# A change to a kernel

A Trainium2 kernel in Tile. Each change is traced through the code before it is run; then its result is given, and at the end why.

## The inputs

From the reference program:

~~~python
D_MODEL = 1024
BATCH = 1
SEQ = 512
DEPTH = 2
D_MIX = D_MODEL
FOX_HEADS = 8
FOX_HEAD_DIM = 64
FOX_WIDTH = FOX_HEADS * FOX_HEAD_DIM
Q_BLOCK = 128
S5_WIDTH = D_MIX - FOX_WIDTH
S5_GROUP = 16
S5_GROUPS = S5_WIDTH // S5_GROUP
S5_STATE = 64
EVEN_IN = 3 * FOX_WIDTH + FOX_HEADS + S5_WIDTH
MLSTM_HEADS = 8
MLSTM_HEAD_DIM = D_MIX // MLSTM_HEADS
MLSTM_CHUNK = 64
CONV_WIDTH = 4
ODD_IN = 4 * D_MIX + 2 * MLSTM_HEADS
N_GROUPS = 4
EXPERTS_PER_GROUP = 4
N_EXPERTS = N_GROUPS * EXPERTS_PER_GROUP
EXPERT_TOP_K = 2
D_EXPERT = 256
DN_ALPHA = (2 * DEPTH) ** 0.25
DN_BETA = (8 * DEPTH) ** -0.25
N_EVEN = (DEPTH + 1) // 2
N_ODD = DEPTH // 2
LN_EPS = 1e-5
kernel_name = 'fox_s5_mlstm_hmoe_deepnorm_trunk'
~~~

The reference program's inputs, by name, type and shape:

~~~text
x: float32 [1, 512, 1024]
ln_g: float32 [2, 2, 1024]
ln_b: float32 [2, 2, 1024]
even_w_in: float32 [1, 1024, 2056]
fox_f_bias: float32 [1, 8]
s5_a_re: float32 [1, 32, 64]
s5_a_im: float32 [1, 32, 64]
s5_log_dt: float32 [1, 32]
s5_b_re: float32 [1, 32, 64, 16]
s5_b_im: float32 [1, 32, 64, 16]
s5_c_re: float32 [1, 32, 16, 64]
s5_c_im: float32 [1, 32, 16, 64]
s5_d: float32 [1, 32, 16]
s5_w_glu: float32 [1, 512, 512]
s5_b_glu: float32 [1, 512]
even_w_out: float32 [1, 1024, 1024]
odd_w_in: float32 [1, 1024, 4112]
mlstm_conv_w: float32 [1, 4, 2048]
mlstm_conv_b: float32 [1, 2048]
mlstm_i_bias: float32 [1, 8]
mlstm_f_bias: float32 [1, 8]
odd_w_out: float32 [1, 1024, 1024]
moe_w_group: float32 [2, 1024, 4]
moe_b_group: float32 [2, 4]
moe_w_expert: float32 [2, 4, 1024, 4]
moe_b_expert: float32 [2, 4, 4]
moe_w_gate: float32 [2, 16, 1024, 256]
moe_w_up: float32 [2, 16, 1024, 256]
moe_w_down: float32 [2, 16, 256, 1024]
~~~

## The kernel

This version passes the check below. Parts that the changes do not touch are left out, as marked.

~~~python
from contextlib import ExitStack
import numpy as np
import concourse.bass as bass
import concourse.tile as tile
from concourse import mybir
from concourse.masks import make_identity
F32 = mybir.dt.float32
F32R = mybir.dt.float32r
BF16 = mybir.dt.bfloat16
I32 = mybir.dt.int32
AF = mybir.ActivationFunctionType
ALU = mybir.AluOpType
AX = mybir.AxisListType
PSUM = bass.MemoryType.PSUM
DRAM = bass.MemoryType.DRAM
ALPHA = 4.0 ** 0.25
EPS = 1e-5
MAGIC = 12582912.0
LOG2E = 1.4426950408889634
TWO_PI = 6.283185307179586
S5_AT = 1, 1, 2
QK_AT = 1, 3
NLAST = 2
def _f(x):
    return float(np.float32(x))
def _parts(value, bits):
    out = []
    rest = value
    for b in bits[:-1]:
        m = np.floor(np.log2(abs(rest)))
        q = 2.0 ** (b - 1 - m)
        p = np.round(rest * q) / q
        out.append(float(p))
        rest -= p
    out.append(_f(rest))
    return out
LN2_P = _parts(0.6931471805599453, (12, 24))
PI2_P = _parts(TWO_PI, (9, 9, 24))
class Trunk:
    def __init__(self, ctx, tc, I, out, dbg=None, stop=None):
        self.tc, self.nc, self.I, self.out = tc, tc.nc, I, out
# ... lines 42 to 47 left out
        def pool(name, bufs=1, **kw):
            return ctx.enter_context(tc.tile_pool(name=name, bufs=bufs, **kw))
# ... lines 50 to 54 left out
    BUFS = {"raw": 1, "raw2": 1, "wh": 2, "wl": 2, "x8": 4, "ca": 2, "s2": 9, "a": 9,
            "t": 5, "pt": 8, "xr": 4}
    def t(self, tag, shape, dtype=F32):
        self.n += 1
        return self.sp.tile(shape, dtype, tag=tag, bufs=self.BUFS[tag], name=f"{tag}_{self.n}")
    def sm(self, tag, shape, dtype=F32, bufs=2):
        self.n += 1
        return self.sp.tile(shape, dtype, tag=tag, bufs=bufs, name=f"{tag}_{self.n}")
    def p(self, tag, shape, dtype=F32):
        self.n += 1
        return self.ps.tile(shape, dtype, tag=tag, bufs=2,
                            name=f"{tag}_{self.n}")
    def D(self, name, ap):
        if name in self.dbg:
            self.nc.sync.dma_start(self.dbg[name], ap)
    def consts(self):
        nc, cp, I = self.nc, self.cp, self.I
        self.s5prm = cp.tile([128, 3, 32], F32, name="s5prm")
        nc.gpsimd.dma_start(self.s5prm, I["s5p"])
        self.ident = cp.tile([128, 128], F32, name="ident")
        make_identity(nc, self.ident)
        self.identb = cp.tile([128, 128], BF16, name="identb")
# ... lines 77 to 81 left out
        self.maskqk = cp.tile([128, 128], BF16, name="maskqk")
# ... lines 83 to 87 left out
        self.maskjt = cp.tile([128, 128], BF16, name="maskjt")
# ... lines 89 to 93 left out
        self.tri = cp.tile([128, 128], BF16, name="tri")
        nc.vector.tensor_copy(self.tri, tr)
        self.onesb = cp.tile([128, 128], BF16, name="onesb")
# ... lines 97 to 103 left out
        self.sel = cp.tile([128, 2, 8], F32R, name="sel")
        nc.vector.tensor_copy(self.sel, sl)
        self.onesr = cp.tile([128, 1], F32R, name="onesr")
        nc.vector.tensor_copy(self.onesr, self.onesb[:, 0:1])
        self.ones = cp.tile([128, 1], F32, name="ones")
        nc.gpsimd.memset(self.ones, 1.0)
        self.nhalf = cp.tile([128, 1], F32, name="nhalf")
        nc.gpsimd.memset(self.nhalf, -0.5)
        self.sgn2 = cp.tile([128, 1], F32, name="sgn2")
        nc.gpsimd.memset(self.sgn2[0:64], 1.0)
        nc.gpsimd.memset(self.sgn2[64:128], -1.0)
        self.low = cp.tile([128, 5, 4, 4], BF16, name="low")
# ... lines 116 to 118 left out
        self.eoff = cp.tile([128, 16], F32, name="eoff")
        nc.gpsimd.iota(self.eoff, pattern=[[1, 16]], base=0, channel_multiplier=0,
                       allow_small_or_imprecise_dtypes=True)
        self.rover = cp.tile([128, 4], F32, name="rover")
        nc.gpsimd.iota(self.rover, pattern=[[128, 4]], base=2048, channel_multiplier=1,
                       allow_small_or_imprecise_dtypes=True)
        self.rgap = cp.tile([128, 4], F32, name="rgap")
        nc.vector.tensor_scalar(self.rgap, self.rover, -1.0, 2560.0, op0=ALU.mult, op1=ALU.add)
        self.iota1 = cp.tile([128, 128], F32, name="iota1")
        nc.gpsimd.iota(self.iota1, pattern=[[1, 128]], base=1, channel_multiplier=0,
                       allow_small_or_imprecise_dtypes=True)
        self.yd = self.dr.tile([2561, 1024], F32, name="yd")
        self.yo = [self.dr.tile([6145, 512], F32, name=f"yo{i}") for i in range(2)]
        self.cd = self.dr.tile([8192, 16], F32, name="cd")
        self.co = self.dr.tile([8192, 16], F32, name="co")
        self.xr = [None] * 4
    def router_consts(self):
        nc, cp = self.nc, self.cp
# ... lines 137 to 142 left out
        self.rw = cp.tile([128, 2, 8, 20], F32, name="rw")
        self.rs = cp.tile([128, 2, 20], F32, name="rs")
        self.rb = cp.tile([128, 2, 20], F32, name="rb")
# ... lines 146 to 157 left out
    def zero_rows(self, i):
# ... lines 159 to 169 left out
        if i < NLAST:
            nc.sync.dma_start(last[:, 2 * i:2 * i + 2, :], z[:, None, :].to_broadcast([128, 2, 512]))
    def split(self, h, l, src, scale=None, eng=None):
        nc = self.nc
        if scale is None:
            a = nc.scalar.copy(h, src)
            b = (eng or nc.vector).tensor_sub(l, src, h.bitcast(F32))
            return a, b
        else:
            nc.scalar.activation(h, src, AF.Copy, scale=scale)
            nc.vector.scalar_tensor_tensor(l, src, scale, h.bitcast(F32),
                                           op0=ALU.mult, op1=ALU.subtract)
    def prefetch(self, shape, *a, **kw):
        self.ahead.append(self.load_piece(shape, *a, fresh=True, **kw))
    def load_piece(self, shape, htag="wh", ltag="wl", rtag="raw", eng=None, fresh=False, chunks=None, at=None, deps=None):
        nc = self.nc
        if self.ahead and not fresh:
            return self.ahead.pop(0)
        src = self.I["w"][self.piece_i if at is None else at]
        self.piece_i += at is None
        if rtag == "a":
            n = shape[1] // 2
            raws = [self.t("a", [128, 1024]) for _ in range(2)]
            for i, raw in enumerate(raws):
                nc.sync.dma_start(raw, src[:, i * 1024:(i + 1) * 1024])
            h = self.t(htag, shape, F32R)
            l = self.t(ltag, shape, F32R)
            for i, raw in enumerate(raws):
                cs = np.s_[:, i * n:(i + 1) * n, :]
                self.split(h[cs], l[cs], raw.rearrange("p (a b) -> p a b", a=n), eng=eng)
            return h, l
        raw = self.t(rtag, [128, 2048])
        h = self.t(htag, shape, F32R)
        l = self.t(ltag, shape, F32R)
        rv = raw.rearrange("p (a b) -> p a b", a=shape[1])
        if chunks is None:
            nc.sync.dma_start(raw, src)
            for ins, d in zip(self.split(h, l, rv, eng=eng), deps or ()):
                if d is not None:
                    self.after(ins, [d])
        else:
            sv = src.rearrange("p (a b) -> p a b", a=shape[1])
            n = shape[1] // 4
            for c in range(4):
                cs = np.s_[:, c * n:(c + 1) * n, :]
                nc.sync.dma_start(rv[cs], sv[cs])
                chunks(c)
                self.split(h[cs], l[cs], rv[cs])
        return h, l
    def mm3(self, ps, a, b, first, last, ai, bi):
        nc = self.nc
        aH, aL = a
        bH, bL = b
        nc.tensor.matmul(ps, lhsT=aH[ai], rhs=bH[bi], start=first, stop=False)
        nc.tensor.matmul(ps, lhsT=aH[ai], rhs=bL[bi], start=False, stop=False)
        nc.tensor.matmul(ps, lhsT=aL[ai], rhs=bH[bi], start=False, stop=last)
    def load_ln(self, i):
        nc = self.nc
        g = self.t("a", [128, 1024])
        nc.sync.dma_start(g, self.I["ln"][2 * i:2 * i + 1, :].to_broadcast([128, 1024]))
        b = self.t("a", [128, 1024])
        nc.sync.dma_start(b, self.I["ln"][2 * i + 1:2 * i + 2, :].to_broadcast([128, 1024]))
        return g, b
    def rstd(self, ve):
        rs = self.sm("lnrs", [128, 1])
        self.last_pow = self.nc.gpsimd.tensor_tensor(rs, ve, self.nhalf, op=ALU.pow)
        return rs
    def ln_stats(self, y):
        V = self.nc.vector
        st = self.sm("lnst", [128, 2, 6])
        for i in range(2):
            V.bn_stats(st[:, i, :], y[:, i * 512:(i + 1) * 512])
        mv = self.sm("lnmv", [128, 2])
        V.bn_aggr(mv, st)
        ve = self.sm("lnve", [128, 1])
        V.tensor_scalar(ve, mv[:, 1:2], EPS, None, op0=ALU.add)
        return mv[:, 0:1], self.rstd(ve)
    def ln_apply(self, y, gb, mu, rs):
        V = self.nc.vector
        g, b = gb
        V.scalar_tensor_tensor(y, y, mu, g, op0=ALU.subtract, op1=ALU.mult)
        V.scalar_tensor_tensor(y, y, rs, b, op0=ALU.mult, op1=ALU.add)
    def ln_sums(self, y, s, gb):
        nc = self.nc
        V = nc.vector
        g, b = gb
        mu = self.sm("lnmu", [128, 1], bufs=4)
        V.tensor_scalar(mu, s[:, 0:1], s[:, 1:2], -1.0 / 1024, op0=ALU.add, op1=ALU.mult)
        yield
        q = self.sm("lns", [128, 1], bufs=4)
        junk = self.t("t", [128, 1024], BF16)
        self.last_act = nc.scalar.activation(junk, y, AF.Square, bias=mu, accum_out=q)
        V.scalar_tensor_tensor(y, y, mu, g, op0=ALU.add, op1=ALU.mult)
        ve = self.sm("lnve", [128, 1])
        V.tensor_scalar(ve, q, 1.0 / 1024, EPS, op0=ALU.mult, op1=ALU.add)
        rs = self.rstd(ve)
        yield
        self.last_ln = V.scalar_tensor_tensor(y, y, rs, b, op0=ALU.mult, op1=ALU.add)
        yield
    def proj_T(self, w, cols, x):
        ps = self.p("pj", [128, 512])
        for k in range(8):
            self.mm3(ps, w, (x[k // 4][0], x[k // 4][1]), k == 0, k == 7,
                     np.s_[:, k, cols], np.s_[:, k % 4, :])
        return ps
    def proj_tok(self, x, evac, eng=None):
        w = self.load_piece([128, 8, 256], eng=eng)
        for tp in range(2):
            ps = self.p("pj", [128, 2, 256])
            for i in range(2):
                tb = 2 * tp + i
                for k in range(8):
                    self.mm3(ps[:, i, :], x[k // 4], w, k == 0, k == 7,
                             np.s_[:, k % 4, tb * 128:(tb + 1) * 128], np.s_[:, k, :])
            evac(tp, ps)
            yield
    def gate_rows(self, w, x, m):
        ps = self.p("sm", [m, 512])
        for k in range(8):
            self.mm3(ps, w, x[k // 4], k == 0, k == 7, np.s_[:, k, :], np.s_[:, k % 4, :])
        return ps
    def small_w(self, name, m):
        nc = self.nc
        raw = self.t("t", [128, 8 * 40])
        nc.sync.dma_start(raw[:, :8 * m], self.I[name])
        h = self.t("pt", [128, 8, 40], F32R)
        l = self.t("pt", [128, 8, 40], F32R)
        self.split(h[:, :, :m], l[:, :, :m], raw[:, :8 * m].rearrange("p (a b) -> p a b", a=8))
        return h[:, :, :m], l[:, :, :m]
    def log_sigmoid(self, z):
        nc = self.nc
        ab = self.t("t", [8, 512])
        nc.vector.scalar_tensor_tensor(ab, z, -1.0, z, op0=ALU.mult, op1=ALU.min)
        e = self.t("t", [8, 512])
        nc.scalar.activation(e, ab, AF.Exp)
        ln = self.t("t", [8, 512])
        nc.scalar.activation(ln, e, AF.Ln, bias=1.0)
        nc.vector.scalar_tensor_tensor(z, z, 0.0, ln, op0=ALU.min, op1=ALU.subtract)
        return z
    def row_pair(self, src, name):
        nc = self.nc
        r = self.t("t", [128, 512], F32R)
        nc.gpsimd.memset(r.bitcast(F32), 0.0)
        nc.scalar.activation(r[0:8], src, AF.Copy, scale=-1.0)
        nc.vector.scalar_tensor_tensor(r[32:40], src, -1.0, r[0:8].bitcast(F32),
                                       op0=ALU.mult, op1=ALU.subtract)
        return r
    def mixer0(self):
        nc = self.nc
        x = [(self.t("x8", [128, 4, 512], F32R), self.t("x8", [128, 4, 512], F32R)) for _ in range(2)]
        raw = [self.t("ca", [128, 4, 512]) for _ in range(2)]
        def load_x(c):
            for i in (2 * c, 2 * c + 1):
                q, k = i // 4, i % 4
                nc.sync.dma_start(raw[q][:, k, :], self.I["xT"][q][:, k, :])
                sp = self.split(x[q][0][:, k, :], x[q][1][:, k, :], raw[q][:, k, :])
                if i == 0:
                    self.first_x = sp[1]
        ud = [self.dr.tile([8, 128, 64], F32, name=f"ud{b}") for b in range(4)]
        for half in range(2):
            if half == 0:
                w = self.load_piece([128, 8, 256], chunks=load_x)
            else:
                w = self.load_piece([128, 8, 256], rtag="a", eng=nc.gpsimd)
            for c in range(2):
                ps = self.proj_T(w, np.s_[c * 128:(c + 1) * 128], x)
# ... lines 336 to 355 left out
            def evac_v(tp, ps):
                vt = self.t("a", [128, 2, 2, 256], F32R)
                self.split(vt[:, 0], vt[:, 1], ps)
                vv.append(vt)
            list(self.proj_tok(x, evac_v))
            v.append(vv)
        self.ca = (self.t("ca", [128, 4, 512], F32R), self.t("ca", [128, 4, 512], F32R))
# ... lines 363 to 366 left out
        for pr in range(4):
# ... lines 368 to 370 left out
            for slot, last_att in enumerate(self.fox_pair(pr, x, v, cneg)):
                if slot:
                    atts.append(last_att)
                if slot == S5_AT[0]:
                    yt.append(next(st[pr]))
                if slot == S5_AT[1] and pr < 3:
                    next(st[pr + 1])
                if slot == S5_AT[2] and pr < 2:
                    next(st[pr + 2])
        self.D("y5", yt[0][0])
# ... lines 381 to 384 left out
    def fox_pair(self, pr, x, v, cneg):
        nc = self.nc
        w = self.load_piece([128, 8, 256])
        qT = self.t("a", [128, 2, 512], F32R)
        self.split(qT[:, 0, :], qT[:, 1, :], self.proj_T(w, np.s_[0:128], x), scale=0.125)
        kT = self.t("a", [128, 2, 512], F32R)
        self.split(kT[:, 0, :], kT[:, 1, :], self.proj_T(w, np.s_[128:256], x))
        yield
        for hh in range(2):
# ... lines 394 to 396 left out
            P = []
# ... lines 398 to 428 left out
    def s5_tmp(self, shape=(128, 32), dtype=F32):
        return self.sm("s5t", list(shape), dtype, bufs=11)
# ... lines 431 to 457 left out
    def s5_params(self):
        nc, I, T, cp = self.nc, self.I, self.s5_tmp, self.cp
        V = nc.vector
        prm = self.s5prm
        are, aim, ldt = prm[:, 0, :], prm[:, 1, :], prm[:, 2, :]
        box, at = self.t("raw2", [128, 2048]), [0]
        def keep(n=None):
            m = 32 * (n or 1)
            at[0] += m
            v = box[:, at[0] - m:at[0]]
            return v if n is None else v.rearrange("p (a b) -> p a b", a=n)
# ... lines 469 to 471 left out
        V.tensor_tensor(ad, are, dt, op=ALU.mult)
        ph = T()
        V.tensor_tensor(ph, aim, dt, op=ALU.mult)
# ... lines 475 to 477 left out
        V.tensor_scalar(n, n, MAGIC, None, op0=ALU.subtract)
# ... lines 479 to 481 left out
        V.tensor_scalar(x, ph, 0.5, None, op0=ALU.mult)
        x2 = T()
        V.tensor_tensor(x2, x, x, op=ALU.mult)
# ... lines 485 to 487 left out
        def horner(coefs):
            q = T()
            V.tensor_scalar(q, x2, coefs[-1], None, op0=ALU.mult)
            for c in coefs[-2:0:-1]:
                V.scalar_tensor_tensor(q, q, c, x2, op0=ALU.add, op1=ALU.mult)
            return q
# ... lines 494 to 496 left out
        V.scalar_tensor_tensor(sh, sq, 1.0, x, op0=ALU.add, op1=ALU.mult)
        ch = T()
        V.tensor_scalar(ch, cq, 1.0, None, op0=ALU.add)
        co = T()
        V.tensor_tensor(co, sh, sh, op=ALU.mult)
        V.tensor_scalar(co, co, -2.0, 1.0, op0=ALU.mult, op1=ALU.add)
        si = T()
        V.scalar_tensor_tensor(si, sh, 2.0, ch, op0=ALU.mult, op1=ALU.mult)
        ss = T()
        V.tensor_scalar(ss, si, sgn2, -1.0, op0=ALU.mult, op1=ALU.mult)
        PR, PI = keep(9), keep(9)
# ... lines 508 to 512 left out
        V.tensor_tensor(lim, mag, si, op=ALU.mult)
# ... lines 514 to 516 left out
        V.tensor_tensor(den, are, are, op=ALU.mult)
        d2 = T()
        V.tensor_tensor(d2, aim, aim, op=ALU.mult)
        V.tensor_tensor(den, den, d2, op=ALU.add)
        V.reciprocal(den, den)
        ZR, ZI = keep(), keep()
        a1, a2 = T(), T()
        V.tensor_tensor(a1, num, are, op=ALU.mult)
        V.tensor_tensor(a2, lim, aim, op=ALU.mult)
        V.tensor_tensor(a1, a1, a2, op=ALU.add)
        V.tensor_tensor(ZR, a1, den, op=ALU.mult)
        V.tensor_tensor(a1, lim, are, op=ALU.mult)
        V.tensor_tensor(a2, num, aim, op=ALU.mult)
        V.tensor_tensor(a1, a1, a2, op=ALU.subtract)
        V.scalar_tensor_tensor(ZI, a1, sgn2, den, op0=ALU.mult, op1=ALU.mult)
# ... lines 532 to 548 left out
        V.tensor_tensor(R8, mag, mag, op=ALU.mult)
        V.tensor_tensor(R8, R8, R8, op=ALU.mult)
        V.tensor_tensor(R8, R8, R8, op=ALU.mult)
# ... lines 552 to 559 left out
        CS = []
        for i in range(2):
            C_, S_ = keep(9), keep(9)
# ... lines 563 to 575 left out
    def s5_batch(self, b, ud):
        nc, I, s5 = self.nc, self.I, self.s5
        V, G = nc.vector, nc.gpsimd
        E = V if b == 0 else G
# ... lines 580 to 595 left out
        def outer(out, tr, ti, m1, m2):
            sh = [128, 4, 8, 16]
            for h in range(2):
                g4 = slice(h * 4, h * 4 + 4)
                o = out[:, g4]
                t2 = self.t("pt", sh)
                E.tensor_tensor(o, tr[:, :, g4].rearrange("p s g -> p g s")[:, :, :, None].to_broadcast(sh),
                                m1[:, g4, None, :].to_broadcast(sh), op=ALU.mult)
                V.tensor_tensor(t2, ti[:, :, g4].rearrange("p s g -> p g s")[:, :, :, None].to_broadcast(sh),
                                m2[:, g4, None, :].to_broadcast(sh), op=ALU.mult)
                V.tensor_tensor(o, o, t2, op=ALU.add)
        def rows(x):
            return x.rearrange("p g s c -> p g (s c)")
# ... lines 609 to 611 left out
        WT = self.t("xr", [128, 8, 128])
# ... lines 613 to 617 left out
        CP = self.t("xr", [128, 8, 8, 16])
# ... lines 619 to 623 left out
        TT = self.t("xr", [128, 8, 128])
        last = G.memset(TT, 0.0)
        for q in range(2):
# ... lines 627 to 631 left out
            KT = self.t("pt", [16, 4, 128])
# ... lines 633 to 636 left out
        U = self.t("s2", [128, 8, 64])
        nc.sync.dma_start(U, ud.rearrange("s (c g) j -> (s c) g j", g=8))
        C = self.t("s2", [128, 8, 64])
        S = self.t("s2", [128, 8, 64])
# ... lines 641 to 647 left out
        self.after(G.tensor_tensor(v4(t1), lo(c0), hi(c1), op=ALU.mult), [last] if b == 0 else [])
# ... lines 649 to 660 left out
        V.tensor_tensor(t1, C, bp, op=ALU.mult)
        V.tensor_tensor(t2, S, sw, op=ALU.mult)
        V.tensor_tensor(t1, t1, t2, op=ALU.subtract)
# ... lines 664 to 668 left out
        XH = self.t("s2", [128, 8, 64])
        G.memset(XH[:, :, 0:1], 0.0)
        V.tensor_tensor(t1, C, t2, op=ALU.mult)
        V.tensor_tensor(sw, S, sw, op=ALU.mult)
# ... lines 673 to 679 left out
        yd = self.dr.tile([8, 128, 64], F32, name=f"yd5_{b}")
# ... lines 681 to 687 left out
        V.tensor_scalar(q, q, 0.044715, 1.0, op0=ALU.mult, op1=ALU.add)
        G.tensor_tensor(q, q, yt, op=ALU.mult)
        nc.scalar.activation(q, q, AF.Tanh, scale=0.7978845608028654)
        V.scalar_tensor_tensor(yt, q, 1.0, yt, op0=ALU.add, op1=ALU.mult)
# ... lines 692 to 694 left out
    def glu(self, yt, dep):
# ... lines 696 to 699 left out
        self.after(nc.vector.tensor_scalar(bg, bg, 0.5, None, op0=ALU.mult), [dep])
        out = []
        for ct in range(4):
# ... lines 703 to 707 left out
            th = self.t("t", [128, 512])
            nc.scalar.activation(th, ps, AF.Tanh, scale=0.25, bias=bg[:, ct:ct + 1])
            nc.vector.scalar_tensor_tensor(th, th, 1.0, yt[ct][0], op0=ALU.add, op1=ALU.mult)
            h = self.t("s2", [128, 512], F32R)
# ... lines 712 to 714 left out
            lv = l.rearrange("p (j s) -> p j s", s=8)
            nc.scalar.activation(hv, tv, AF.Copy, scale=0.25)
            last = nc.vector.scalar_tensor_tensor(lv, tv, 0.25, hv.bitcast(F32), op0=ALU.mult, op1=ALU.subtract)
            out.append((h, l))
        return out, last
    def after(self, ins, deps):
        for d in deps:
            self.tc.add_manual_dep(ins.ins, d.ins.name, mybir.DependencyInfo(
                mybir.DependencyClass.NoSync, mybir.DependencyReason.DATA), reason="slot order")
    def out_proj(self, cat, xsrc, lnid, deps):
        nc = self.nc
        W = []
        for j in range(4):
            tg = ("x8", "x8") if j in (1, 2) else ("wh", "wl")
            W.append(self.load_piece([128, 2, 1024], *tg, "a" if j == 1 else "raw"))
        if xsrc is not None:
            for tb in range(4):
                self.xr[tb] = self.t("xr", [128, 1024])
                self.after(nc.sync.dma_start(self.xr[tb], xsrc[tb * 128:(tb + 1) * 128, :]), deps)
        gb = self.load_ln(lnid)
        first = iter(())
        for tb in range(4):
            ts = np.s_[tb * 128:(tb + 1) * 128]
            lp = self.p("sm", [20, 128])
            y = self.xr[tb]
            for n in range(2):
                ns = np.s_[n * 512:(n + 1) * 512]
                ps = self.p("pj" if n == 0 else "mm", [128, 512])
                for k in range(8):
                    c = cat[k // 4]
                    if isinstance(c, list):
                        a, ai = c[k % 4], np.s_[:, ts]
                    else:
                        a, ai = c, np.s_[:, k % 4, ts]
                    self.mm3(ps, a, W[k // 2], k == 0, k == 7, ai, np.s_[:, k % 2, ns])
                xt = y[:, ns]
                nc.vector.scalar_tensor_tensor(xt, xt, ALPHA, ps, op0=ALU.mult, op1=ALU.add)
            if tb == 3:
                first = self.dispatch_first()
# ... lines 754 to 767 left out
            self.route(tb, lnid // 2, gb, lT, mu, rs, first)
        self.D(f"x1_{lnid}", self.xr[0])
    def route(self, tb, layer, gb, lT, mu, rs, first):
        nc = self.nc
        V = nc.vector
        x = self.xr[tb]
        self.flush()
        lp = self.p("sm", [128, 20])
        nc.tensor.transpose(lp, lT, self.ident[0:20, 0:20])
        for _ in first:
            pass
        xs = (self.t("a", [128, 1024], F32R), self.t("a", [128, 1024], F32R))
        lg = self.sm("rlg", [128, 5, 4])
        lf = lg.rearrange("p a b -> p (a b)")
        V.scalar_tensor_tensor(lf, self.rs[:, layer], mu, lp, op0=ALU.mult, op1=ALU.add)
        V.scalar_tensor_tensor(lf, lf, rs, self.rb[:, layer], op0=ALU.mult, op1=ALU.add)
        self.ln_apply(x, gb, mu, rs)
        sh = [128, 5, 4, 4]
# ... lines 786 to 789 left out
        V.tensor_tensor(gt, lj, li, op=ALU.is_gt)
        V.tensor_tensor(eq, lj, li, op=ALU.is_equal)
        V.tensor_tensor(eq, eq, self.low, op=ALU.mult)
        V.tensor_tensor(gt, gt, eq, op=ALU.add)
        rk = self.sm("rrk", [128, 5, 4])
        V.tensor_reduce(rk, gt, axis=AX.X, op=ALU.add)
        mx = self.sm("rmx", [128, 5])
        V.tensor_reduce(mx, lg, axis=AX.X, op=ALU.max)
# ... lines 798 to 806 left out
        V.tensor_copy(selb, sel.rearrange("p a b -> p (a b)"))
        spl = self.split(xs[0], xs[1], x)
        if tb == 0:
            self.selbs, self.cm, self.xs, self.ses = [], [], [], []
            self.rows = self.sm("rrow", [128, 4, 2])
            self.pos = self.sm("rpos", [128, 4, 2], I32)
        self.selbs.append(selb)
        self.xs.append(xs)
        cnt = self.p("sm", [128, 16])
        for i in range(tb + 1):
            nc.tensor.matmul(cnt, lhsT=self.tri if i == tb else self.onesb, rhs=self.selbs[i],
                             start=i == 0, stop=i == tb)
        s16 = sel.rearrange("p a b -> p (a b)")
# ... lines 820 to 823 left out
            self.after(spl[1], [cmi])
        self.cm.append(cm)
        v = self.sm("rv", [128, 16])
        V.scalar_tensor_tensor(v, cnt, 16.0, self.eoff, op0=ALU.mult, op1=ALU.add)
        sv = self.sm("rsv", [128, 16])
        rows = self.rows[:, tb]
        ssum = self.sm("rss", [128, 1])
        V.scalar_tensor_tensor(sv, v, 1.0, s16, op0=ALU.mult, op1=ALU.mult, accum_out=ssum)
        V.tensor_reduce(rows[:, 0:1], sv, axis=AX.X, op=ALU.max)
        V.tensor_tensor(rows[:, 1:2], ssum, rows[:, 0:1], op=ALU.subtract)
        pos = self.pos[:, tb]
        V.tensor_copy(pos, rows)
        gs = self.sm("rgsum", [128, 1])
        V.tensor_reduce(gs, ex[:, 0, :], axis=AX.X, op=ALU.add)
        se = self.sm("rse", [128, 16], bufs=5)
        self.ses.append(se)
        es = self.sm("res", [128, 1])
        V.scalar_tensor_tensor(se, ex[:, 1:5, :].rearrange("p a b -> p (a b)"), 1.0, s16,
                               op0=ALU.mult, op1=ALU.mult, accum_out=es)
        V.tensor_tensor(es, es, gs, op=ALU.mult)
        V.reciprocal(es, es)
        V.tensor_scalar(se, se, es, None, op0=ALU.mult)
        def scatter(r, deps=False):
            ins = nc.gpsimd.indirect_dma_start(
                out=self.cd[:, :], out_offset=bass.IndirectOffsetOnAxis(ap=pos[:, r:r + 1], axis=0),
                in_=se, in_offset=None)
            if deps:
                self.after(ins, [self.last_pow])
        for r in range(2):
            if tb < 2 or tb == 2 and r == 0:
                scatter(r)
            else:
                self.later.append(lambda r=r: scatter(r, tb < 3))
        if tb == 3:
            tot = self.p("sm", [128, 16])
            for i in range(4):
                nc.tensor.matmul(tot, lhsT=self.onesb, rhs=self.selbs[i], start=i == 0, stop=i == 3)
            mc = self.sm("rmc", [1, 1], I32)
            V.tensor_reduce(mc, tot[0:1, :], axis=AX.X, op=ALU.max)
            self.maxcnt = mc
    def flush(self):
        for f in self.later:
            f()
        self.later = []
    def sources(self):
        V = self.nc.vector
        T = lambda dt=F32: self.sm("rsr", [128, 4, 2], dt, bufs=4)
        rows, d, last, e = self.rows, T(), T(), T(I32)
        V.tensor_scalar(e, self.pos, 15, None, op0=ALU.bitwise_and)
        V.tensor_scalar(last, e, 15.5 - NLAST, None, op0=ALU.is_ge)
        V.scalar_tensor_tensor(last, rows, 2047.5, last, op0=ALU.is_lt, op1=ALU.mult)
        V.tensor_copy(d[:, :, 0], self.rover)
        V.scalar_tensor_tensor(d[:, :, 1], rows[:, :, 0], 2047.5, self.rgap, op0=ALU.is_ge, op1=ALU.mult)
        V.tensor_tensor(d[:, :, 1], d[:, :, 1], self.rover, op=ALU.add)
        V.tensor_tensor(d, d, rows, op=ALU.subtract)
        V.scalar_tensor_tensor(d, rows, 2047.5, d, op0=ALU.is_ge, op1=ALU.mult)
        V.tensor_tensor(rows, rows, d, op=ALU.add)
        V.tensor_scalar(d, rows, -1.0, 2560.0, op0=ALU.mult, op1=ALU.add)
        V.tensor_tensor(d, d, last, op=ALU.mult)
        V.tensor_tensor(rows, rows, d, op=ALU.add)
        self.src = self.sm("rsrc", [128, 4, 2], I32)
        V.tensor_copy(self.src, rows)
    MOE_TAGS = (("wh", "wl"), ("x8", "x8"))
    MOE_RAW = "raw", "ca", "ca"
    def moe_piece(self, base, i, j):
        return self.load_piece([128, 2, 1024] if i % 3 == 2 else [128, 4, 512], *self.MOE_TAGS[j % 2],
                               "raw2" if j == 3 else self.MOE_RAW[(j - (j > 3)) % 3], at=base + i,
                               eng=self.nc.gpsimd if i % 3 == 2 and 2 < i < 42 or i in (42, 45) else None,
                               deps=self.routed if j == 3 else (None, self.routed[1]) if j in (1, 2) else None)
    def hidden(self, gu):
        return self.hidden_T(self.hidden_act(gu))
    def hidden_act(self, gu):
        nc = self.nc
        th = self.t("t", [128, 256])
        nc.scalar.activation(th, gu[:, 0:256], AF.Tanh, scale=0.5)
        nc.vector.scalar_tensor_tensor(th, th, 1.0, gu[:, 0:256], op0=ALU.add, op1=ALU.mult)
        nc.vector.scalar_tensor_tensor(th, th, 0.5, gu[:, 256:512], op0=ALU.mult, op1=ALU.mult)
        return th
    def hidden_T(self, th):
        tp = self.p("sm", [128, 2, 128])
        for k in range(2):
            self.nc.tensor.transpose(tp[:, k, :], th[:, k * 128:(k + 1) * 128], self.ident)
        return tp
    def tok_T(self, x):
        for q in range(2):
            tp = self.p("tp", [128, 4, 128])
            for k in range(4):
                kk = q * 4 + k
                self.nc.tensor.transpose(tp[:, k, :], x[:, kk * 128:(kk + 1) * 128], self.ident)
            yield q, tp
    def dispatch(self, cms, ks, back=None):
# ... lines 915 to 917 left out
        for i in range(2):
            oh = self.t("t", [128, 2, n], F32R)
            for j in range(2):
# ... lines 921 to 925 left out
                ohs.append(oh[:, j, :])
        for m in range(n // 128 if back is not None else 0):
            tp = self.p("tp", [128, 512])
            for tb in range(4):
# ... lines 930 to 934 left out
        for q in range(8 // ks):
            tp = self.p("tp", [128, ks, n])
            for k in range(ks):
                cs = slice((q * ks + k) * 128, (q * ks + k + 1) * 128)
                for tb in range(4):
                    for i in range(2):
                        nc.tensor.matmul(tp[:, k, :], lhsT=self.xs[tb][i][:, cs], rhs=ohs[tb],
                                         start=tb + i == 0, stop=tb + i == 4)
            yield q, tp
    def dispatch_first(self):
# ... lines 945 to 952 left out
        for q in range(4):
            tp = self.p(("pj", "mm")[q % 2], [128, 2, 256])
            self.banks.append(tp)
            for k in range(2):
                cs = slice((2 * q + k) * 128, (2 * q + k + 1) * 128)
                for tb in range(3):
                    for i in range(2):
                        nc.tensor.matmul(tp[:, k, :], lhsT=self.xs[tb][i][:, cs], rhs=ohs[tb],
                                         start=k + tb + i == 0, stop=False)
                yield
    def onehots(self, oh, tb):
        for m in range(2):
            self.nc.vector.tensor_scalar(oh[:, m * 128:(m + 1) * 128], self.iota1, self.cm[tb][:, m:m + 1], None,
                                         op0=ALU.is_equal)
    def dispatch_rest(self):
        for q, tp in enumerate(self.banks):
            for k in range(2):
                cs = slice((2 * q + k) * 128, (2 * q + k + 1) * 128)
                for i in range(2):
                    self.nc.tensor.matmul(tp[:, k, :], lhsT=self.xs[3][i][:, cs], rhs=self.oh3,
                                          start=False, stop=k + i == 2)
            yield q, tp
    def pair_parts(self, p, out, back=None):
        cms = [[c[:, e:e + 1] for c in self.cm] for e in (2 * p, 2 * p + 1)]
        for q, tp in self.dispatch(cms, 2, back) if p else self.dispatch_rest():
            if p % 2:
                hl = [self.t("s2", [128, 2, 256], F32R) for _ in range(2)]
            else:
                if q % 2 == 0:
                    full = [self.t("xr", [128, 4, 256], F32R) for _ in range(2)]
                hl = [f[:, (q % 2) * 2:(q % 2) * 2 + 2, :] for f in full]
            self.banked.append(self.split(hl[0], hl[1], tp))
            for k in range(2):
                out.append((hl[0][:, k, :], hl[1][:, k, :]))
            yield
    def experts(self, layer):
        nc = self.nc
        yd = self.yd[0:2048, :].rearrange("(p e) d -> e p d", e=16)
        base = self.piece_i
        x = []
        self.banked = []
        self.onehots(self.oh3, 3)
        self.overflow(layer, base)
        for _ in self.pair_parts(0, x):
            pass
        self.flush()
        self.sources()
        cb = self.sm("s5bc", [128, 256], bufs=1)
        nc.sync.dma_start(cb, self.cd[0:2048, :].rearrange("(p e) c -> p (e c)", e=16))
        back, last, gus, xs, used = [], [], {}, {0: x}, iter(range(48))
        prep = None
        def gate_up(e):
            es = slice((e % 2) * 128, (e % 2 + 1) * 128)
            gus[e] = gu = self.p("pj", [128, 512])
            for q in range(2):
                w = self.moe_piece(base, 3 * e + q, next(used))
                for k in range(4):
                    xk = xs[e // 2][q * 4 + k]
                    self.mm3(gu, xk, w, q == 0 and k == 0, q == 1 and k == 3, np.s_[:, es], np.s_[:, k, :])
        for e in range(16):
            if e % 2 == 0 and e < 14:
                xs[e // 2 + 1] = []
                prep = self.pair_parts(e // 2 + 1, xs[e // 2 + 1], back if e == 12 else None)
            if e < 15:
                gate_up(e)
# ... lines 1018 to 1022 left out
            hT = (self.t("pt", [128, 2, 128], F32R), self.t("pt", [128, 2, 128], F32R))
            self.split(hT[0], hT[1], tp)
            next(prep, None)
            w = self.moe_piece(base, 3 * e + 2, next(used))
            c = cb[:, 17 * e:17 * e + 1]
            if e < 16 - NLAST:
                yo = self.t("a", [128, 1024])
            else:
                yo = (self.t("a", [128, 1024], F32R), self.t("a", [128, 1024], F32R))
                last.append(yo)
            for n in range(2):
                ns = np.s_[n * 512:(n + 1) * 512]
                ps = self.p("mm", [128, 512])
                for k in range(2):
                    self.mm3(ps, hT, w, k == 0, k == 1, np.s_[:, k, :], np.s_[:, k, ns])
                if e < 16 - NLAST:
                    nc.scalar.activation(yo[:, ns], ps, AF.Copy, scale=c)
                else:
                    self.split(yo[0][:, ns], yo[1][:, ns], ps, scale=c)
            if e < 16 - NLAST:
                nc.scalar.dma_start(yd[e], yo)
            if e == 15 - NLAST:
                self.gather()
                gb = self.load_ln(2 * layer + 1)
        self.piece_i += 48
        return back, last, gb
    def gather(self):
        nc = self.nc
        for tb in range(4):
            self.xr[tb] = self.t("xr", [128, 1024])
            nc.scalar.activation(self.xr[tb], self.xs[tb][0].bitcast(F32), AF.Copy, scale=ALPHA)
            nc.vector.scalar_tensor_tensor(self.xr[tb], self.xs[tb][1].bitcast(F32), ALPHA, self.xr[tb],
                                           op0=ALU.mult, op1=ALU.add)
        for r in range(2):
            for tb in range(4):
                nc.gpsimd.indirect_dma_start(
                    out=self.xr[tb], out_offset=None, in_=self.yd[:, :],
                    in_offset=bass.IndirectOffsetOnAxis(ap=self.src[:, tb, r:r + 1], axis=0),
                    compute_op=ALU.add)
    def overflow(self, layer, base):
        nc = self.nc
        yds = [y[1:6145, :].rearrange("(q p e) d -> q e p d", p=128, e=16) for y in self.yo]
        rv = nc.values_load(self.maxcnt[0:1, 0:1], min_val=0, max_val=1024)
        with self.tc.If(rv > 128):
            cs = self.dr.tile([128, 4, 16], F32, name=f"cs{layer}")
            for tb in range(4):
                nc.sync.dma_start(cs[:, tb, :], self.cm[tb])
            z = self.t("t", [128, 512])
            nc.gpsimd.memset(z, 0.0)
            for h in range(2):
                nc.sync.dma_start(self.co.rearrange("(h p a) b -> h p (a b)", h=2, p=128)[h], z)
            for tb in range(4):
                for r in range(2):
                    nc.gpsimd.indirect_dma_start(
                        out=self.co[:, :], in_=self.ses[tb], in_offset=None,
                        out_offset=bass.IndirectOffsetOnAxis(ap=self.pos[:, tb, r:r + 1], axis=0))
            cd = self.co.rearrange("(q p e) c -> q e p c", p=128, e=16)
            for r in range(1, 4):
                with self.tc.For_i(0, 16, 1) as e:
                    def chunk(q, k):
                        w = self.t("t", [128, 512])
                        nc.sync.dma_start(w, self.I["w"][bass.ds(e * 3 + (base + q), 1), :, k * 512:(k + 1) * 512]
                                          .rearrange("a p d -> (a p) d"))
                        return w
                    cc = self.sm("occ", [128, 4])
                    nc.sync.dma_start(cc, cs[:, :, bass.ds(e, 1)].rearrange("p a b -> p (a b)"))
                    cb = self.sm("ocb", [128, 1])
                    nc.sync.dma_start(cb, cd[r, bass.ds(e, 1), :, bass.ds(e, 1)].rearrange("a p c -> (a p) c"))
                    nc.vector.tensor_scalar(cc, cc, 128.0 * r, None, op0=ALU.subtract)
                    gu = self.p("sm", [128, 512])
                    for q, tp in self.dispatch([[cc[:, tb:tb + 1] for tb in range(4)]], 4):
                        xT = self.t("t", [128, 4, 128])
                        nc.vector.tensor_copy(xT, tp)
                        for k in range(4):
                            nc.tensor.matmul(gu, lhsT=xT[:, k, :], rhs=chunk(q, k),
                                             start=q == 0 and k == 0, stop=q == 1 and k == 3)
                    tp = self.hidden(gu)
                    hT = self.t("pt", [128, 2, 128])
                    nc.vector.tensor_copy(hT, tp)
                    for n in range(2):
                        ps = self.p("tp", [128, 512])
                        for k in range(2):
                            nc.tensor.matmul(ps, lhsT=hT[:, k, :], rhs=chunk(2, 2 * k + n), start=k == 0, stop=k == 1)
                        yo = self.t("t", [128, 512])
                        nc.vector.tensor_scalar(yo, ps, cb, None, op0=ALU.mult)
                        nc.sync.dma_start(yds[n][r - 1, bass.ds(e, 1)].rearrange("a p d -> (a p) d"), yo)
            src = self.sm("osrc", [128, 4, 2], I32, bufs=1)
            nc.vector.tensor_scalar(src, self.pos, 2047, 0, op0=ALU.subtract, op1=ALU.max)
            own = self.yd[2048:2560, :].rearrange("(a p) d -> a p d", p=128)
            for tb in range(4):
                for n in range(2):
                    ys = []
                    for r in range(2):
                        ys.append(self.t("t", [128, 512]))
                        nc.gpsimd.indirect_dma_start(
                            out=ys[r], out_offset=None, in_=self.yo[n][:, :],
                            in_offset=bass.IndirectOffsetOnAxis(ap=src[:, tb, r:r + 1], axis=0))
                    nc.vector.tensor_tensor(ys[0], ys[0], ys[1], op=ALU.add)
                    nc.sync.dma_start(own[tb][:, n * 512:(n + 1) * 512], ys[0])
    def moe(self, layer, done):
        nc = self.nc
        back, last, gb = self.experts(layer)
        ln = []
        for tb in range(6):
            if tb < 4:
                x = self.xr[tb]
                s = self.sm("lnsm", [128, 2], bufs=4)
                for n in range(2):
                    ns = np.s_[n * 512:(n + 1) * 512]
                    ps = self.p("pj" if n == 0 else "mm", [128, 512])
                    for i in range(NLAST):
                        for j in range(2):
                            nc.tensor.matmul(ps, lhsT=back[i][:, tb * 128:(tb + 1) * 128], rhs=last[i][j][:, ns],
                                             start=i + j == 0, stop=i == NLAST - 1 and j == 1)
                    nc.vector.scalar_tensor_tensor(x[:, ns], ps, 1.0, x[:, ns], op0=ALU.mult, op1=ALU.add,
                                                   accum_out=s[:, n:n + 1])
# ... lines 1139 to 1142 left out
            if tb > 1:
                next(ln[tb - 2])
                if tb == 2 and layer == 0:
                    self.prefetch([128, 8, 256], deps=(self.last_act, self.last_ln))
                done(tb - 2, self.xr[tb - 2])
    def x_parts(self):
        self.x = [(self.t("x8", [128, 4, 512], F32R), self.t("x8", [128, 4, 512], F32R)) for _ in range(2)]
    def x_T(self, tb, x):
        if tb == 0:
            self.x_parts()
        for q, tp in self.tok_T(x):
            qs = np.s_[:, :, tb * 128:(tb + 1) * 128]
            self.split(self.x[q][0][qs], self.x[q][1][qs], tp)
    def mlstm_gates(self, x):
        nc = self.nc
        V = nc.vector
# ... lines 1159 to 1171 left out
        V.tensor_tensor_scan(Gm, a, a, 0.0, op0=ALU.max, op1=ALU.max)
        self.ng = self.t("s2", [128, 512], F32R)
        nc.gpsimd.memset(self.ng.bitcast(F32), 0.0)
        for src, p in ((Gm, 0), (Fc, 64)):
            if p:
                V.tensor_tensor(Fc, Fc, Gm, op=ALU.add)
            nc.scalar.activation(self.ng[p:p + 8], src, AF.Copy, scale=-1.0)
            V.scalar_tensor_tensor(self.ng[p + 32:p + 40], src, -1.0, self.ng[p:p + 8].bitcast(F32),
                                   op0=ALU.mult, op1=ALU.subtract)
        yield
        tp = self.p("tp", [128, 4, 8])
        for tb in range(4):
# ... lines 1184 to 1186 left out
    def conv_silu(self, ps, i):
        nc = self.nc
        V = nc.vector
        y = self.t("t", [128, 512])
        nc.scalar.activation(y, ps, AF.Identity, scale=self.cw[:, i, 3:4], bias=self.cb[:, i:i + 1])
        for d in (1, 2, 3):
            V.scalar_tensor_tensor(y[:, d:], ps[:, :512 - d], self.cw[:, i, 3 - d:4 - d], y[:, d:],
                                   op0=ALU.mult, op1=ALU.add)
        th = self.t("t", [128, 512])
        nc.scalar.activation(th, y, AF.Tanh, scale=0.5)
        V.scalar_tensor_tensor(y, th, 1.0, y, op0=ALU.add, op1=ALU.mult)
# ... lines 1198 to 1200 left out
    def mixer1(self):
# ... lines 1202 to 1207 left out
        self.ca = (self.t("ca", [128, 4, 512], F32R), self.t("ca", [128, 4, 512], F32R))
        cb = []
        vs, ths, qk = {}, {}, {}
        def load_v(pr):
            vs[pr] = v = []
            def evac_v(tp, ps):
                vt = self.t("a", [128, 2, 2, 256], F32R)
                self.split(vt[:, 0], vt[:, 1], ps)
                v.append(vt)
            return self.proj_tok(x, evac_v, nc.gpsimd)
        def load_o(pr):
            w = self.load_piece([128, 8, 256], eng=nc.gpsimd, deps=(self.last_act, self.last_pow) if pr == 0 else None)
            ths[pr] = self.t("a", [128, 2, 512])
            for hh in range(2):
                nc.scalar.activation(ths[pr][:, hh, :], self.proj_T(w, np.s_[hh * 128:(hh + 1) * 128], x),
                                     AF.Tanh, scale=0.5)
                yield
        def load_qk(h):
            w = self.load_piece([128, 8, 256], eng=nc.gpsimd)
            qk[h] = []
            for i in range(2):
                qk[h].append(self.conv_silu(self.proj_T(w, np.s_[i * 128:(i + 1) * 128], x), 8 * i + h))
                yield
# ... lines 1231 to 1236 left out
        for h in range(8):
            W = []
# ... lines 1239 to 1259 left out
    def mlstm_scores(self, h, q, k, W):
        nc = self.nc
        V = nc.vector
        selh = self.sel[:, 0, h:h + 1].to_broadcast([128, 128])
        parts = [(self.t("pt", [128, 512], F32R), self.t("pt", [128, 512], F32R)) for _ in range(3)]
        for jb in range(4):
# ... lines 1266 to 1273 left out
            D = self.t("t", [128, 512])
# ... lines 1275 to 1282 left out
    def mlstm_out(self, h, W, v, th, dst):
        nc = self.nc
        V = nc.vector
# ... lines 1286 to 1301 left out
        V.tensor_tensor(r, r, den, op=ALU.max)
        V.reciprocal(r, r)
        V.scalar_tensor_tensor(r, th[:, h % 2, :], 1.0, r, op0=ALU.add, op1=ALU.mult)
        V.tensor_tensor(r, r, num, op=ALU.mult)
# ... lines 1306 to 1317 left out
        def store(tb, x):
            for n in range(2):
                ns = np.s_[n * 512:(n + 1) * 512]
                self.nc.sync.dma_start(self.out[tb * 128:(tb + 1) * 128, ns], x[:, ns])
        self.moe(1, store)
def make_body(tc, I, out, dbg=None, stop=None):
    with ExitStack() as ctx:
        T = Trunk(ctx, tc, I, out, dbg, stop)
        T.run()
def pack(inp):
    A = lambda n: np.asarray(inp[n])
    C = np.ascontiguousarray
    def kt(w, n):
        return w.reshape(n, 128, -1).transpose(1, 0, 2).reshape(128, 2048)
    P = []
    ew, ow = A("even_w_in")[0], A("odd_w_in")[0]
    def wout(w):
        for j in range(4):
            P.append(kt(w[j * 256:(j + 1) * 256], 2))
# ... lines 1337 to 1341 left out
    def moe(l):
        for e in range(16):
            gu = np.concatenate([A("moe_w_gate")[l, e], A("moe_w_up")[l, e]], axis=1)
            P.append(kt(gu[:512], 4))
            P.append(kt(gu[512:], 4))
            P.append(kt(A("moe_w_down")[l, e], 2))
# ... lines 1348 to 1355 left out
    moe(0)
    def vo(base, pr):
        P.append(kt(ow[:, base + pr * 256:base + (pr + 1) * 256], 8))
    def qk(h):
        P.append(kt(np.concatenate([ow[:, h * 128:(h + 1) * 128], ow[:, 1024 + h * 128:1024 + (h + 1) * 128]], 1), 8))
# ... lines 1361 to 1369 left out
    def cols(w, n):
        return w.reshape(8, 128, n).transpose(1, 0, 2).reshape(128, 8 * n)
    x = A("x")[0]
    dup = lambda a: np.concatenate([a, a], 0)
    are, aim = A("s5_a_re")[0].T, A("s5_a_im")[0].T
# ... lines 1375 to 1400 left out
def kernel(**inputs):
    import concourse.bacc as bacc
    from concourse.bass_utils import run_bass_kernel_spmd
    nc = bacc.Bacc("TRN2", target_bir_lowering=False, num_devices=1)
    arrays = pack(inputs)
    I = {k: nc.dram_tensor("in_" + k, v.shape, F32, kind="ExternalInput").ap() for k, v in arrays.items()}
    out = nc.dram_tensor("out_0", (1, 512, 1024), F32, kind="ExternalOutput").ap()
    with tile.TileContext(nc) as tc:
        make_body(tc, I, out[0])
    r = run_bass_kernel_spmd(nc, [{"in_" + k: v for k, v in arrays.items()}], core_ids=[0])
    return r.results[0]["out_0"]
~~~

## The check

Each version is built for the chip and then run in the instruction-level simulator with its race detector on. The run must end, and the outputs must be finite and agree with the reference within bounds. A version can fail by a data race, a semaphore race, a deadlock, NaN or inf, wrong values, a read of memory that it has not written, or a refusal by the build. The simulator fills memory that was never written with NaN and refuses most reads of bytes that still belong to an earlier tile. Tile gives a tile its slot at its first write; tiles of one tag take their slots in the order in which the code first writes them, while other ready work may be reordered; a deadlock over slots is found when the kernel is built.

## Change 1, to the kernel above

~~~diff
--- before.py
+++ after.py
@@ -261,7 +261,7 @@
         self.last_act = nc.scalar.activation(junk, y, AF.Square, bias=mu, accum_out=q)
         V.scalar_tensor_tensor(y, y, mu, g, op0=ALU.add, op1=ALU.mult)
         ve = self.sm("lnve", [128, 1])
-        V.tensor_scalar(ve, q, 1.0 / 1024, EPS, op0=ALU.mult, op1=ALU.add)
+        V.tensor_scalar(ve, q, 1.0 / 1024, EPS / ALPHA ** 2, op0=ALU.mult, op1=ALU.add)
         rs = self.rstd(ve)
         yield
         self.last_ln = V.scalar_tensor_tensor(y, y, rs, b, op0=ALU.mult, op1=ALU.add)
@@ -842,7 +842,7 @@
                                op0=ALU.mult, op1=ALU.mult, accum_out=es)
         V.tensor_tensor(es, es, gs, op=ALU.mult)
         V.reciprocal(es, es)
-        V.tensor_scalar(se, se, es, None, op0=ALU.mult)
+        V.tensor_scalar(se, se, es, 1.0 / ALPHA, op0=ALU.mult, op1=ALU.mult)
         def scatter(r, deps=False):
             ins = nc.gpsimd.indirect_dma_start(
                 out=self.cd[:, :], out_offset=bass.IndirectOffsetOnAxis(ap=pos[:, r:r + 1], axis=0),
@@ -888,7 +888,7 @@
     def moe_piece(self, base, i, j):
         return self.load_piece([128, 2, 1024] if i % 3 == 2 else [128, 4, 512], *self.MOE_TAGS[j % 2],
                                "raw2" if j == 3 else self.MOE_RAW[(j - (j > 3)) % 3], at=base + i,
-                               eng=self.nc.gpsimd if i % 3 == 2 and 2 < i < 42 or i in (42, 45) else None,
+                               eng=self.nc.gpsimd if i % 3 == 2 and 2 < i < 42 else None,
                                deps=self.routed if j == 3 else (None, self.routed[1]) if j in (1, 2) else None)
     def hidden(self, gu):
         return self.hidden_T(self.hidden_act(gu))
@@ -992,7 +992,6 @@
         x = []
         self.banked = []
         self.onehots(self.oh3, 3)
-        self.overflow(layer, base)
         for _ in self.pair_parts(0, x):
             pass
         self.flush()
@@ -1041,6 +1040,8 @@
                     self.split(yo[0][:, ns], yo[1][:, ns], ps, scale=c)
             if e < 16 - NLAST:
                 nc.scalar.dma_start(yd[e], yo)
+            if e == 1:
+                self.overflow(layer, base)
             if e == 15 - NLAST:
                 self.gather()
                 gb = self.load_ln(2 * layer + 1)
@@ -1050,9 +1051,7 @@
         nc = self.nc
         for tb in range(4):
             self.xr[tb] = self.t("xr", [128, 1024])
-            nc.scalar.activation(self.xr[tb], self.xs[tb][0].bitcast(F32), AF.Copy, scale=ALPHA)
-            nc.vector.scalar_tensor_tensor(self.xr[tb], self.xs[tb][1].bitcast(F32), ALPHA, self.xr[tb],
-                                           op0=ALU.mult, op1=ALU.add)
+            nc.vector.tensor_tensor(self.xr[tb], self.xs[tb][0].bitcast(F32), self.xs[tb][1].bitcast(F32), op=ALU.add)
         for r in range(2):
             for tb in range(4):
                 nc.gpsimd.indirect_dma_start(
~~~

### Trace

1. The hunks in order.
 - `ln_sums`: the epsilon constant in `ve` becomes `EPS / ALPHA ** 2`; same [128,1] tile.
 - `route`: `se` gets a second immediate multiply by `1.0 / ALPHA`; [128,16], tag `rse`.
 - `moe_piece`: pieces 42 and 45 split their low part on the Vector engine instead of GpSimd; tags `wh/wl/x8` unchanged.
 - `experts`: `self.overflow` leaves its place before `pair_parts(0, x)`.
 - `experts`: the same call now runs at the end of the trip `e == 1`; tags inside are `t`, `pt`, `sm`, `tp`, `occ`, `ocb`, `osrc`, and DRAM `co`, `cs`, `yo`, `yd`.
 - `gather`: a ScalarE copy and a Vector fused op become one `tensor_tensor` add, writing `xr`.

2. Algebra. The residual was ALPHA·x + m, and is now x + m/ALPHA, so it is the old value divided by ALPHA. The mean scales by 1/ALPHA and the variance by 1/ALPHA². With eps/ALPHA² the normalised value is identical. Does another caller of `ln_sums` keep the old scale? The rows that reach it carry `accum_out=s[:, n:n + 1]` sums, which are made in `moe`; `out_proj` still forms `xt, xt, ALPHA, ps` and its statistics helper `ln_stats` has its own `EPS`. The printed lines give the two paths separate epsilons, so they agree.

3. Does every expert contribution get 1/ALPHA exactly once? `se` is scaled before `scatter` writes it to `self.cd`; `cb` is read from `cd`, and `c = cb[:, 17 * e:17 * e + 1]` scales both the e < 14 path and the last two experts. Overflow tokens use `self.ses[tb]`, which holds the same tile object, written to `co` and read as `cb` there. `self.ses.append(se)` stands before the scaling, but it stores the tile, and the scatter to `co` comes later in program order. All three routes are scaled once.

4. Legality of the new scalars. `tensor_scalar(se, se, es, 1.0 / ALPHA, ...)` has a [128,1] pointer and an immediate. The Trainium skill's page on DVE scalar operands states that an immediate is fp32 whatever the other scalar's dtype, so the mix is allowed. All operands start at partition 0.

5. `gather`. The add reads `xs[tb][0]` and `xs[tb][1]`, both F32R viewed as F32 in SBUF, and writes an F32 [128,1024] tile: same shapes, quadrant 0 on each side. The high and low parts sum to x. ScalarE's write is gone, so no earlier initialiser of `xr` is needed: the add writes all of it. The indirect accumulating DMAs then depend on that write.

6. Can the `xr` slots be had? There are four. Pair 6 (e = 12, 13) holds two, read last by `gate_up(13)`, emitted before `gather` at the end of e = 13; pair 7 uses `s2`. The tiles of pair 6 are therefore finished by earlier code, and no later reader holds a slot that `gather` needs.

7. Pieces 42 and 45. Both are SBUF to SBUF splits through `(eng or nc.vector).tensor_sub`, the same operands as every default piece. Only the engine's queue changes; j = 42 and 45 carry no `deps`. The tag order of `h` and `l` stays as the code writes it.

8. Overflow's inputs at its new place. `pos`, `ses`, `cm`, `xs`, `maxcnt` are written in `route`. Does `sources()`, now ahead of it, damage any? It rewrites `rows` in place, while `pos` is only read (`bitwise_and` into `e`). Overflow reads `self.pos`, never `rows`. `rse` has 5 buffers for 4 tiles per layer; `rpos` and `rmc` get one tile per layer out of the default two. `base` is taken before the loop and `moe_piece` passes `at=base + i`, so `piece_i` has not moved.

9. Slots across the conditional. Tag `t` has 5 buffers. Inside, `dispatch` keeps two `oh` tiles, and `xT`, `w` and other `t` tiles need slots too, so all five slots must be free of readers that come after the block. Could pair 1's two `oh` tiles, made by `prep` at e = 0, still be held? That would leave three and jam. At e = 2 `prep` is replaced, then `gate_up(2)` indexes `xs[1][q * 4 + k]` up to 7. Each trip of `pair_parts` appends two entries, so all four trips must have run by the end of e = 1, or Python would fail on the index in unchanged code. Hence the last matmul on `ohs` is emitted before the conditional. All five slots can drain.

10. The other tags. `tp` (2 buffers): pair 1's fourth tile is read by its `split` before the `yield`. `sm`: `hidden_T` of e = 1 was evacuated by `self.split(hT[0], hT[1], tp)`. `pt` (8): `hT` of e = 1 is read by the down projection already emitted. The nine `a` slots hold eight `xs` halves, and overflow takes none. `banks` in `pj/mm`, formerly held across the conditional, are now finished by `dispatch_rest` before it.

11. DRAM order. Overflow's result goes to `self.yd[2048:2560, :]`; experts 0 and 1 store to rows below 2048. `gather` at e = 13 reads `yd` after both in program order, and `yd` is a tile, so the dependence is recorded and waits are generated. Issue order on the queues is not relied upon. `co` is zeroed, scattered and read only inside the block; `cd` is separate.

12. Ordering hints. `self.after` edges printed here point from a later instruction to an earlier one: `routed` and `last_pow` arise in `route`. `self.banked` is now non-empty when overflow calls `dispatch`; whether left-out lines of `dispatch` use it is not visible, and nothing printed makes it a fault. Lines 1018 to 1022 of `experts` are left out too; step 9 needs only the printed indexing.

13. Weighing. The riskiest new access is overflow's use of `t` and `tp` slots in the middle of the expert loop; it is closed by `xk = xs[e // 2][q * 4 + k]`, which forces pair 1 complete beforehand. The rescaling is exact and the rewritten `gather` fully initialises `xr`. What remains is the unseen use of `banked` and the builder's scheduling of the moved block. The forecast is that the version passes.

Verdict before the run: it passes the check (chance of passing: 83 in 100).

### Result

The version passed the check. It also gave the right result on a Trainium2 chip.

## Why change 1 passed

A near version deadlocked:

~~~text
DeadlockException: Deadlock detected!
Tile t_737_3498 (needed by I-3492, BassTileConditionalBlock from kernel.py::1065) is waiting for a slot of tag 't' of pool 'data' (bufs=5); only 2 of that tag's slots are held (by t_720_3395, t_721_3400), but this control-flow block can't start until as many are free as its body uses.
Tile x8_887_4287 (needed by I-4290, InstTensorCopy from kernel.py::175) is waiting for a slot of tag 'x8' of pool 'data' (bufs=4); all of that tag's slots are held by x8_857_4140, x8_858_4141, x8_867_4183, x8_868_4184.
[cut]
~~~

From that version to this one:

~~~diff
--- before.py
+++ after.py
@@ -1041,5 +1041,5 @@
             if e < 16 - NLAST:
                 nc.scalar.dma_start(yd[e], yo)
-            if e == 0:
+            if e == 1:
                 self.overflow(layer, base)
             if e == 15 - NLAST:
~~~

The fragile place is where `self.overflow(layer, base)` now stands, inside the expert loop. The deciding rule is printed in the message: the control-flow block "can't start until as many are free as its body uses". Tag `t` has five slots.

In the near version the block stood at `e == 0`. Pair 1's generator had then started but not finished. Its `dispatch` makes two `oh` tiles of tag `t`, and matmuls emitted after the block still read them. These are likely t_720_3395 and t_721_3400. Three free slots were too few for the body, which itself takes `oh`, `xT`, `w` and other `t` tiles. The block waited for slots whose remaining readers come after it in the code. The x8_887_4287 line is likely the same stall seen further along.

With `if e == 1:` pair 1 is complete before the block. `xs[e // 2][q * 4 + k]` in `gate_up(2)` reads index 7 of `xs[1]`. Each `pair_parts` trip appends two entries, so all four trips, and with them the last `rhs=ohs[tb]` matmul, are already emitted.

The rescaling holds too: `se` takes 1/ALPHA once, before either scatter, epsilon takes 1/ALPHA², and the new `tensor_tensor` writes all of `xr` before the accumulating gathers.

The trace in hindsight. The forecast was right. Step 9 decided it and foresaw the near version's jam, counting three free slots.
Step 6 is false: "Pair 6 (e = 12, 13) holds two". `full` makes two `xr` tiles at q = 0 and two at q = 2, four in all; they still end with `gate_up(13)`, before `gather`.
Step 12 is false: "`routed` and `last_pow` arise in `route`". `last_pow` is set in `rstd`, and no printed line sets `routed`. Its claim that the printed `self.after` edges point to an earlier instruction also overlooks `self.after(spl[1], [cmi])` in `route`: that holds a split emitted earlier behind `cmi`, which is likely made in the left-out lines just above the call. The change leaves that edge alone.
Step 7's "j = 42 and 45" is unproven, since `j` is `next(used)` and `gate_up(15)` is not printed; `deps` needs only j outside 1 to 3.
Step 2 rested partly on left-out lines of `moe`. The pass settles the doubts about `banked` and about placing the block.

To carry over. When a conditional block is moved into a loop with a half-run generator, list the tiles made before the block and read after it, and check that their tag still has as many free slots as the block's body takes for tiles of its own, at most the tag's `bufs` (here all five of `t`).
